# A change to a kernel

A Trainium2 kernel in raw Bass. Each change is traced through the code before it is run; then its result is given, and at the end why.

## The inputs

From the reference program:

~~~python
D_MODEL = 2048
BATCH = 1
SEQ = 256
DEPTH = 1
D_MIX = D_MODEL
D_POOL = D_MIX // 2
POOL_WINDOWS = (2, 4, 8, 16)
N_POOL_GROUPS = len(POOL_WINDOWS)
POOL_GROUP = D_POOL // N_POOL_GROUPS
D_ATTN = D_MIX - D_POOL
HEAD_DIM = 128
N_HEADS = D_ATTN // HEAD_DIM
IDX_HEADS = 16
IDX_DIM = 64
TOPK_MAX = 256
Q_BLOCK = 128
D_FF = 5632
CONV_WIDTH = 3
EPS = 1e-6
D_IN = D_POOL + 3 * D_ATTN + IDX_HEADS * IDX_DIM + IDX_DIM + IDX_HEADS
D_MIX_2 = D_MODEL
CONV_W = D_MIX_2 // 2
CONV_GROUPS = 16
GLA_HEADS = 4
GLA_DV = D_MIX_2 - CONV_W
HEAD_V = GLA_DV // GLA_HEADS
GLA_DK = GLA_DV // 2
HEAD_K = GLA_DK // GLA_HEADS
GATE_RANK = 16
GATE_TAU = 16
CHUNK = 64
CONV_K = 3
D_IN_2 = 3 * CONV_W + 2 * GLA_DK + 2 * GLA_DV + GATE_RANK
_drawn_inputs = setup_inputs
def setup_inputs(seed=0):
    out = dict(first_inputs(seed))
    for name, value in second_inputs(seed + 1).items():
        if name != "x":
            out[name + "_2"] = value
    return out
def setup_inputs(seed=0):
    import zlib
    import numpy as np
    out = dict(_drawn_inputs(seed))
    spreads = {}
    factors = {'pool_scale': 4.679,
     'q_norm_g': 8.0,
     'k_norm_g': 8.0,
     'ffn_norm_g': 4.056,
     'conv_b': 8.0,
     'b_mod_2': 4.57,
     'mix_pre_w_2': 13.27,
     'mix_post_w_2': 40.816,
     'gate_w2_2': 2.964,
     'gate_b_2': 200.0,
     'gla_norm_w_2': 200.0,
     'ffn_pre_w_2': 20.405,
     'ffn_post_w_2': 42.136}
    for name, (base, spread) in spreads.items():
        noise = np.random.default_rng([zlib.crc32(name.encode()), seed]).standard_normal(out[name].shape)
        drawn = base * np.exp(spread * noise) if base else spread * noise
        out[name] = jnp.asarray(drawn.astype(out[name].dtype))
    for name, factor in factors.items():
        out[name] = (out[name] * factor).astype(out[name].dtype)
    return out
~~~

## The kernel

This version passes the check below. Parts that the changes do not touch are left out, as marked.

~~~python
from contextlib import ExitStack
import numpy as np
import concourse.bass as bass
from concourse import mybir
F32 = mybir.dt.float32
F32R = mybir.dt.float32r
ALU = mybir.AluOpType
ACT = mybir.ActivationFunctionType
AX_X = mybir.AxisListType.X
P = 128
D = 2048
S = 256
TT = S // P
KT = D // P
# ... lines 15 to 19 left out
HD = 128
# ... lines 21 to 25 left out
GLA_DV = 256
# ... lines 27 to 31 left out
BLOCK = 512
KC = 4
CHUNK_EL = KC * BLOCK
HALF = CHUNK_EL // 2
RAW_SLOTS = 4
HL_SLOTS = 4
# ... lines 38 to 46 left out
A_ATTN, A_FFN, A_PSC, A_MPRE, A_FPRE, A_MPOST, A_GB, A_QG, A_KG, A_GLA, A_CW = 0, 16, 32, 40, 56, 72, 88, 92, 93, 94, 96
# ... lines 48 to 50 left out
XT_PIECES = ((0, 1), (1, 2), (2, 4), (4, 6), (6, 8), (8, 12), (12, 16))
XT_STARTS = {a: i for i, (a, b) in enumerate(XT_PIECES)}
# ... lines 53 to 120 left out
def two_blocks(nc, consts, x_in, xT_in, cols_in, rests, out, w):
    with ExitStack() as ctx:
# ... lines 123 to 125 left out
        def sem(name):
            if name not in sems:
                sems[name] = ctx.enter_context(nc.semaphore(name))
            return sems[name]
        raw = sb("raw", [P, RAW_SLOTS, CHUNK_EL])
        w_hi = sb("w_hi", [P, HL_SLOTS, HALF], F32R)
        w_lo = sb("w_lo", [P, HL_SLOTS, HALF], F32R)
# ... lines 133 to 168 left out
        def sm(at, n=1):
# ... lines 170 to 183 left out
        xt = reg(4096, 4096).rearrange("p (k s) -> p k s", k=KT)
        gain_first = reg(4096 - KT, KT)
# ... lines 186 to 228 left out
        a_raw = region_r[:, 10240:18432].rearrange("p (k l s) -> p k l s", k=KT, l=2)
# ... lines 230 to 241 left out
        raw_full = [sem(f"raw_full{s}") for s in range(RAW_SLOTS)]
        hi_ready = sem("hi_ready")
        lo_ready = sem("lo_ready")
# ... lines 245 to 247 left out
        act_hi = sem("act_hi")
        act_ready = sem("act_ready")
# ... lines 250 to 259 left out
        FILL = {"in1": 0, "out1": 2, "up1": 3, "in2": 5, "out2": 6, "up2": 7}
# ... lines 261 to 280 left out
        BEFORE_DOWN = {"down1": PH["up1"].pairs[-1], "down2": PH["up2"].pairs[-1]}
# ... lines 282 to 285 left out
        def _(sp):
            def slot_free(n, r=0, stride=16):
# ... lines 288 to 290 left out
                if kind == "g":
                    sp.wait_ge(lo_ready, 2 * (at + 1) + r * stride)
                else:
                    sp.wait_ge(mod_step, at + 1 + r * UNIT_OPS)
            def settled(value):
                return value if type(value) is int else sp.snap(value)
            def load_columns(n, src):
# ... lines 298 to 307 stand in the diff
                             src.rearrange("(k p) n -> p k n", p=P)).then_inc(raw_full[n % RAW_SLOTS], 16)
                if n == 2:
                    load_xT(6)
                if n == 3:
                    sp.dma_start(con[:, 0:C_LVL], consts[:, 0:C_LVL]).then_inc(sem("con_first"), 16)
            def load_xT(i):
                a, b = XT_PIECES[i]
                sp.dma_start(xt[:, a:b, :].rearrange("p k s -> p (k s)"), xT_in[:, KT + S * a:KT + S * b]).then_inc(sem(f"xt_loaded{i}"), 16)
            def load_x():
                sp.wait_ge(sem("sum_spread"), 1)
                for t in range(TT):
                    sp.dma_start(x[:, t, :], x_in[t * P:(t + 1) * P, :]).then_inc(sem("x_loaded"), 16)
            def load_mod(n, c, unit, r):
                src = w["w_mod_2"][bass.ds(settled(unit * BLOCK + c * P + r * BLOCK), P), :]
                slot_free(n, r)
                sp.dma_start(raw[:, n % RAW_SLOTS, :], src).then_inc(raw_full[n % RAW_SLOTS], 16)
            def pairs(name, wt, column, step=0, beside=None):
                ph = PH[name]
                def body(i0, i, r, layout):
                    pair = ph.pairs[i0]
                    for n, kind, at in pair_items(pair):
                        if kind == "g":
                            blk, c = divmod(at - pair.m0, 4)
                            k0 = K_ORDER[name][c] * KC * P
                            src = wt[k0:k0 + KC * P, bass.ds(settled(column(i0, blk) + step * r), BLOCK)]
                            slot_free(n, r)
                            if layout == "S":
                                k0, n0 = c % 2 * 2 * KC * P, column(i0, blk) + S * (c // 2)
                                sp.dma_start(raw[:, n % RAW_SLOTS, :].rearrange("p (k n) -> p k n", k=2 * KC),
                                             wt[k0:k0 + 2 * KC * P, n0:n0 + S].rearrange("(k p) n -> p k n", p=P)).then_inc(
                                                 raw_full[n % RAW_SLOTS], 16)
                                continue
                            load_columns(n, src)
# ... lines 341 to 344 left out
                run_pairs(sp, name, body)
            def down(name, wt):
                ph = PH[name]
                def load(n, kt, r):
                    src = wt[bass.ds(settled(kt * P), P), :]
                    slot_free(n, r)
                    sp.dma_start(raw[:, n % RAW_SLOTS, :], src).then_inc(raw_full[n % RAW_SLOTS], 16)
                for j in range(4):
                    load(ph.n0 + j, j, 0)
                with sp.Fori(0, (FT - 4) // DOWN_BODY) as r:
# ... lines 355 to 359 left out
            def load_rest(name):
                sp.dma_start(REST[name], rests[name]).then_inc(sem(f"rest_{name}"), 16)
            def load_parameters():
                load_rest("in1")
                sp.dma_start(col.rearrange("p n r -> p (n r)"), cols_in).then_inc(sem("cols_loaded"), 16)
                sp.dma_start(con[:, C_LVL:C_N], consts[:, C_LVL:C_N]).then_inc(sem("con_rest"), 16)
                sp.dma_start(c_row[:], w["c_2"].rearrange("(o d) -> o d", o=1).partition_broadcast(P)).then_inc(sem("c_loaded"), 16)
            def load_pool():
                sp.wait_ge(w_used, 2 * (PH["in1"].rest + 1))
                sp.dma_start(pool_w, w["pool_w"].rearrange("g (c p) d -> p g c d", p=P)).then_inc(sem("pool_w_loaded"), 16)
            pairs("in1", w["w_in"], lambda i, blk: IN1_STARTS[i] + BLOCK * blk, beside={RAW_SLOTS + 1: load_parameters, PH["in1"].pairs[2].n0 + 4: load_x, PH["in1"].pairs[2].n0 + 7: load_pool})
            pairs("out1", w["w_out"], lambda i, blk: 1024 * i + BLOCK * blk)
            pairs("up1", w["w_up"], lambda i, blk: BLOCK * i + F * blk, BLOCK)
            sp.wait_ge(sem("pv_done"), 4)
            sp.dma_start(gate_w2, w["gate_w2_2"]).then_inc(sem("gate_loaded"), 16)
# ... lines 375 to 380 left out
            for t in range(TT):
                for n in range(4):
                    cols = slice(BLOCK * n, BLOCK * (n + 1))
                    sp.wait_ge(sem("x_out"), 4 * t + n + 1)
                    sp.dma_start(out[t * P:(t + 1) * P, cols], x[:, t, cols]).then_inc(sem("stored"), 16)
            sp.wait_ge(sem("stored"), 16 * 4 * TT)
        @block.scalar
        def _(act):
            seq = [0]
            def link(ins):
                seq[0] += 1
                ins.then_inc(sem("act_step"), 1)
# ... lines 393 to 401 stand in the diff
                nc.scalar.activation(w_hi[:, hh % HL_SLOTS, :], raw[:, n % RAW_SLOTS, half * HALF:(half + 1) * HALF], ACT.Copy).then_inc(hi_ready, 1)
            def rest_rounds(name, cols):
                act.wait_ge(sem(f"rest_{name}"), 16)
                n_el = KT * cols // 2
                for half in range(2):
                    hh = 2 * PH[name].rest + half
                    act.wait_ge(w_used, hh - HL_SLOTS + 1)
                    nc.scalar.activation(w_hi[:, hh % HL_SLOTS, 0:n_el], REST[name][:, half * n_el:(half + 1) * n_el],
                                         ACT.Copy).then_inc(hi_ready, 1)
            def lead(name, halves=range(4)):
                for h in halves:
                    round_half(PH[name].m0 + h // 2, h % 2)
            def pairs(name, epi, narrow=0, between=None):
                ph = PH[name]
                def body(i0, i, r, layout):
                    pair = ph.pairs[i0]
                    for c in range(8):
# ... lines 419 to 423 left out
                        elif c == 1 and i0 > 0:
# ... lines 425 to 427 left out
                        elif c == 5:
# ... lines 429 to 434 left out
            def low_out_halved(name, i0, blk, sub):
# ... lines 436 to 440 left out
                nc.scalar.activation(low_half_block(name, sub), main(sub).rearrange("p (f l s) -> p f l s", f=2, l=2)[:, :, 1, :],
                                     ACT.Copy).then_inc(sem("halved_low"), 1)
# ... lines 443 to 445 left out
            flat = xt.rearrange("p k s -> p (k s)")
            def square(src, at, total):
                n = src.shape[-1]
                return nc.scalar.activation(flat[:, at:at + n], src, ACT.Square, scale=D ** -0.5, accum_out=sm(total))
# ... lines 450 to 455 left out
            def root_of_last(done, last, rest, dst):
                act.wait_ge(sem(done), 4)
                return nc.scalar.activation(sm(dst), sm(last), ACT.Sqrt, bias=sm(rest))
# ... lines 459 to 462 left out
                act.wait_ge(sem("post_ss"), n + 1)
                root_of_last(f"{('post', 'end')[n // 2]}_sq{n % 2}", LAST + 8 + n, P_RSTD + n, P_SD + n).then_inc(sem("post_sd"), 1)
            def normed_part(p, c):
                act.wait_ge(sem("rstd_ready"), 2 * p)
                cols = slice(BLOCK * c, BLOCK * (c + 1))
                nc.scalar.activation(hn[:, 1, cols], x[:, 1, cols], ACT.Copy, scale=sm(RSTD + 2 * p + 1)).then_inc(sem("hn_act"), 1)
# ... lines 469 to 500 stand in the diff
                                         ACT.Square).then_inc(sem("x_squared"), 1)
            def deviation_row():
                act.wait_ge(sem("sum_spread"), 1)
                nc.scalar.activation(rstd_row[0], side(3)[:, 0:S], ACT.Sqrt, bias=sm(EPS_AT), scale=1.0 / D).then_inc(sem("sd_row"), 1)
            def fill_up(k, gain):
                act.wait_ge(sem("turned"), k + 1)
                for kk in range(2):
                    kt = 2 * k + kk
                    nc.scalar.activation(xt_up[:, kt, :], side(k % 4)[:, S * kk:S * (kk + 1)], ACT.Copy,
                                         scale=gain[:, kt:kt + 1]).then_inc(sem("xt_up"), 1)
                act.wait_ge(sem("xt_up"), 2 * k + 2)
                nc.scalar.activation(a_raw_up[:, 2 * k:2 * k + 2, 0, :], xt_up[:, 2 * k:2 * k + 2, :], ACT.Copy).then_inc(act_hi, 1)
            def rstd_to_row():
                act.wait_ge(sem("rstd_spread"), 1)
                nc.scalar.activation(rstd_row[1], side(0)[:, 0:S], ACT.Copy).then_inc(sem("rstd_out"), 1)
            def scaled_hi(n, src, k):
                act.wait_ge(sem("xt_scaled"), 8 * n + k + 1)
                nc.scalar.activation(a_hi[:, 2 * k:2 * k + 2, :], src[:, 2 * k:2 * k + 2, :], ACT.Copy).then_inc(act_hi, 1)
            def norm(p, name, scale, shift=None):
                def evict(k):
                    act.wait_ge(sem("turned"), 8 * (p - 1) + k + 1)
                    for kk in range(2):
                        kt = 2 * k + kk
                        ins = nc.scalar.activation(xt[:, kt, :], turn_bank(p, k)[:, S * kk:S * (kk + 1)], ACT.Identity,
# ... lines 525 to 528 left out
                for k in range(KT // 2):
                    if shift is None:
                        act.wait_ge(sem("turned"), 8 * (p - 1) + k + 1)
                        for kk in range(2):
                            kt = 2 * k + kk
                            ins = nc.scalar.activation(a_hi[:, kt, :], turn_bank(p, k)[:, S * kk:S * (kk + 1)], ACT.Copy,
                                                       scale=scale[:, kt:kt + 1])
                    elif k == 0:
                        for kk in range(2):
                            act.wait_ge(sem("xt_dve"), 5 * (p - 2) + kk + 1)
                            ins = nc.scalar.activation(a_hi[:, kk, :], xt[:, kk, :], ACT.Copy)
# ... lines 540 to 547 left out
                    ins.then_inc(act_hi, 1)
# ... lines 549 to 552 left out
            def split_mixed(src, kts):
                for k in kts:
                    at = 2 * (k % 4)
                    nc.scalar.activation(a_hi[:, 2 * k:2 * k + 2, :], src[:, at:at + 2, :], ACT.Copy).then_inc(act_hi, 1)
            def epi_z(ph, blk, i0, i, r):
# ... lines 558 to 561 left out
                nc.scalar.activation(z[:, bass.ds(2 * i + blk, 1), :].rearrange("p b n -> p (b n)"), main(blk), ACT.Copy).then_inc(epi_done, 1)
            def epi_none(ph, blk, i0, i, r):
                pass
            def low_out(q, ph, blk, i0, i, r):
# ... lines 566 to 569 left out
                nc.scalar.activation(up_low[blk], quad(blk).rearrange("p (f l s) -> p f l s", f=4, l=2)[:, :, 1, :],
                                     ACT.Copy).then_inc(sem("up_low"), 1)
            def last_tap(q, ph, blk, i0, i, r, tiles):
                layer = q + 1
                dst = (c_gate, c_val)[blk]
# ... lines 575 to 587 left out
            def up(name, q, between=None):
                ph = PH[name]
                def body(i0, i, r, layout):
                    pair = ph.pairs[i0]
                    for c in range(8):
                        blk = c // 4
                        ended = (ph, 0, i0, i, r) if blk else (ph, 1, i0 - 1, i - 1, r)
                        for half in range(2):
# ... lines 596 to 598 left out
                            if i0 == 0 and blk == 0:
                                continue
# ... lines 601 to 609 left out
            def down(name, q, up_name):
                ph, ended = PH[name], (PH[up_name], 1, 10, 10, 0)
                def split_g(j, kt):
                    nc.scalar.activation(a_hi[:, j % 4, :], g[:, bass.ds(kt, 1), :].rearrange("p f s -> p (f s)"),
                                         ACT.Copy).then_inc(sem("g_hi"), 1)
# ... lines 615 to 618 left out
                lead(name, range(3))
                low_out(q, *ended)
                lead(name, range(3, 4))
# ... lines 622 to 630 left out
                        act.wait_ge(w_used, 2 * (ph.m0 + j + 1) + 16 * r)
                        split_g(j, r * DOWN_BODY + (4 + j))
                        for half in range(2):
                            round_half(ph.m0 + 4 + j, half, r, 32 if ph.unit is None else 48)
            def load_table(n):
                nc.scalar.activation(sm(SPARE + n - 1), ones[:, 0:1], ACT.Sqrt)
            def conditioning():
# ... lines 638 to 643 stand in the diff
            def rectify(n):
                K = P * (n // 8 + 1)
                act.wait_ge(sem("is_done"), n + 1)
                if n >= 2:
                    act.wait_ge(sem("relu_used"), n - 1)
                nc.scalar.activation(relu_buf[:, n % 2, :, 0:K], side(n % 4).rearrange("p (j s) -> p j s", j=2)[:, :, 0:K],
                                     ACT.Relu).then_inc(sem("relu_ready"), 1)
            def qk_out(n):
                dst, wcol = ((kT, colA(A_KG)), (qT, colA(A_QG)))[n // 4]
                b, t = divmod(n % 4, 2)
                act.wait_ge(sem("qk_turned"), n + 1)
                nc.scalar.activation(dst[:, 4 * b:4 * b + 4, t * P:(t + 1) * P], side(n % 4).rearrange("p (h s) -> p h s", h=4),
                                     ACT.Copy, scale=wcol).then_inc(sem("qkT_ready"), 1)
# ... lines 657 to 661 left out
            def probs_out(u):
                act.wait_ge(sem("p_turned"), u + 1)
                nc.scalar.activation(pT[u], side(u % 3), ACT.Copy).then_inc(sem("pT_ready"), 1)
            def attn_out(n):
                t, hg, b, _ = ATTEND[n]
                act.wait_ge(sem("pv_done"), n + 1)
                nc.scalar.activation(yT_attn[:, 4 * hg:4 * hg + 4, t * P:(t + 1) * P], side(b).rearrange("p (h s) -> p h s", h=4),
                                     ACT.Copy).then_inc(sem("yT_attn_ready"), 1)
            def pool_out(e):
                act.wait_ge(sem("pool_mixed"), e + 1)
                for f in (2 * e, 2 * e + 1):
                    nc.scalar.activation(yT_pool[:, f, :], pool_bank(e)[:, S * (f % 2):S * (f % 2 + 1)], ACT.Copy,
                                         scale=colA(A_PSC + f)).then_inc(sem("yT_pool_ready"), 1)
            def mixer1(at):
# ... lines 676 to 684 left out
                if 7 <= at < 10:
                    for k in SCALED[at - 7]:
                        scaled_hi(0, xt, k)
                if at == 11:
                    nc.scalar.activation(sm(SPARE), ones[:, 0:1], ACT.Sqrt)
                if at == 12:
                    act.wait_ge(sem("widx_turned"), 1)
                    nc.scalar.activation(sm(WIDX, TT * IDX_HEADS), side(2, TT * IDX_HEADS), ACT.Copy).then_inc(sem("widx_ready"), 1)
# ... lines 693 to 754 left out
            act.wait_ge(epi_done, blocks_before("up1"))
# ... lines 756 to 780 left out
            def row_out(q):
                act.wait_ge(sem("gains_ready"), q + 1)
                with nc.allow_non_contiguous_dma(reason="a vector from columns to a row"):
                    act.dma_start(rows[q].rearrange("(k p) -> p k", p=P), sm(GP, KT)).then_inc(sem("row_out"), 16)
# ... lines 785 to 787 left out
            def mixer2(at):
# ... lines 789 to 791 left out
                if at == 8:
                    act.wait_ge(sem("gate_loaded"), 16)
                    act.wait_ge(sem("stack_zero"), 1)
                    for row in (0, 64):
                        nc.scalar.activation(w_stack[row:row + GATE_RANK, :], gate_w2, ACT.Copy).then_inc(sem("gate_hi"), 1)
                if at == 10:
                    act.wait_ge(w_used, 2 * (PH["in2"].rest + 1))
                    for row in (0, 32):
                        nc.scalar.activation(a_stack[row:row + GATE_RANK, :], side(0)[0:GATE_RANK, 0:S], ACT.Copy).then_inc(sem("alrT_hi"), 1)
# ... lines 801 to 819 left out
                if at in (39, 43):
                    b = (at - 39) // 4
                    act.wait_ge(sem("ccx_ready"), b + 1)
                    for f in range(4 * b, 4 * b + 4):
                        nc.scalar.activation(cx[:, f, :], cc[:, f, :], ACT.Copy, scale=colA(A_CW + 16 + f)).then_inc(sem("mix_tap"), 1)
                if at == 39:
                    act.wait_ge(sem("o_done"), 1)
                    nc.scalar.activation(o_gla.rearrange("p t h e -> p (t h e)"), ps[:, SIDE:SIDE + 2048], ACT.Copy).then_inc(sem("o_out"), 1)
# ... lines 828 to 843 left out
            nc.scalar.activation(a_first[:, :, 0, :], yT_gla[:, 0:2, :], ACT.Copy).then_inc(act_hi, 1)
# ... lines 845 to 889 left out
        def _(dve):
# ... lines 891 to 896 left out
            def low_half(m, half, r=0):
                n, hh = RAW_OF[m], 2 * m + half
                dve.wait_ge(hi_ready, hh + 1 + r * 16)
                v.tensor_tensor(w_lo[:, hh % HL_SLOTS, :], raw[:, n % RAW_SLOTS, half * HALF:(half + 1) * HALF],
                                w_hi[:, hh % HL_SLOTS, :].bitcast(F32), ALU.subtract).then_inc(lo_ready, 1)
            def rest_lows(name, cols):
                n_el = KT * cols // 2
                for half in range(2):
                    hh = 2 * PH[name].rest + half
                    dve.wait_ge(hi_ready, hh + 1)
                    v.tensor_tensor(w_lo[:, hh % HL_SLOTS, 0:n_el], REST[name][:, half * n_el:(half + 1) * n_el],
                                    w_hi[:, hh % HL_SLOTS, 0:n_el].bitcast(F32), ALU.subtract).then_inc(lo_ready, 1)
            def lead(name, halves=range(4)):
                for h in halves:
                    low_half(PH[name].m0 + h // 2, h % 2)
            def mod_chunk(k, r):
                n, c = RAW_OF_MOD[k], k % 4
                dve.wait_ge(raw_full[n % RAW_SLOTS], 16 * (n // RAW_SLOTS + 1) + r * 48)
# ... lines 915 to 969 left out
            def norm(p, name, scale, shift=None):
                f = FILL[name]
                def lows(k):
                    if shift is not None and k == 0:
                        dve.wait_ge(sem("shifted_hi"), p - 1)
                        v.tensor_tensor(a_lo[:, 0, :], xt[:, 0, :], a_hi[:, 0, :].bitcast(F32), ALU.subtract).then_inc(sem("shifted_lo"), 1)
                        dve.wait_ge(act_hi, 8 * f + 1)
                        v.tensor_tensor(a_lo[:, 1, :], xt[:, 1, :], a_hi[:, 1, :].bitcast(F32), ALU.subtract).then_inc(act_ready, 1)
                        return
                    dve.wait_ge(act_hi, 8 * f + k + 1)
# ... lines 980 to 990 left out
                    ins.then_inc(act_ready, 1)
# ... lines 992 to 1018 left out
            def split_mixed(name, src, kts, done):
                for n, k in enumerate(kts):
                    at = 2 * (k % 4)
                    dve.wait_ge(act_hi, 8 * FILL[name] + done + n + 1)
                    v.tensor_tensor(a_lo[:, 2 * k:2 * k + 2, :], src[:, at:at + 2, :], a_hi[:, 2 * k:2 * k + 2, :].bitcast(F32),
                                    ALU.subtract).then_inc(act_ready, 1)
# ... lines 1025 to 1046 left out
            def tap(q, ph, blk, i0, i, r, j):
                row = ((4, 5), (7, 8))[q][j]
                shift = 2 - j
                dst = (c_gate, c_val)[blk]
# ... lines 1051 to 1091 left out
            def down(name, q, up_name):
                ph, up_ph = PH[name], PH[up_name]
                def split_g(j, kt, r):
                    dve.wait_ge(sem("g_hi"), FT * q + j + 1 + DOWN_BODY * r)
                    v.tensor_tensor(a_lo[:, j % 4, :], g[:, bass.ds(kt, 1), :].rearrange("p f s -> p (f s)"),
                                    a_hi[:, j % 4, :].bitcast(F32), ALU.subtract).then_inc(sem("g_split"), 1)
                for j in range(4):
                    split_g(j, j, 0)
                lead(name, range(3))
                up_add(q, up_ph, 1, 10, 10, 0)
                lead(name, range(3, 4))
# ... lines 1103 to 1110 left out
                with dve.Fori(0, (FT - 4) // DOWN_BODY) as r:
                    for n, kind, at in down_items(ph):
                        if kind == "m":
                            mod_chunk(at, r)
                            continue
                        split_g(at - ph.m0, r * DOWN_BODY + (at - ph.m0), r)
                        for half in range(2):
                            low_half(at, half, r)
            def fill_first(name):
# ... lines 1120 to 1150 stand in the diff
                link(v.tensor_tensor(squares[:, at:at + 1024], squares[:, at:at + 1024], squares[:, at + 1024:at + 2048], ALU.add))
                if n:
                    link(v.tensor_tensor(squares[:, 0:1024], squares[:, 0:1024], squares[:, 2048:3072], ALU.add))
                    v.tensor_tensor(squares[:, 0:BLOCK], squares[:, 0:BLOCK], squares[:, BLOCK:2 * BLOCK], ALU.add).then_inc(sem("squares_added"), 1)
            def first_rstd():
                dve.wait_ge(sem("sd_row"), 1)
# ... lines 1157 to 1160 left out
            def scaled(n, src, k):
                dve.wait_ge(sem("rstd_out"), n + 1)
                if n == 0:
                    for kt in (2 * k, 2 * k + 1):
                        ins = v.scalar_tensor_tensor(out=xt[:, kt, :], in0=xt[:, kt, :], scalar=gain_first[:, kt:kt + 1], in1=rstd_row[0],
# ... lines 1166 to 1168 left out
                v.tensor_tensor(src[:, 2 * k:2 * k + 2, :], src[:, 2 * k:2 * k + 2, :], rstd_row[n].unsqueeze(1).to_broadcast([P, 2, S]),
                                ALU.mult).then_inc(sem("xt_scaled"), 1)
            def scaled_lo(n, src, k):
                dve.wait_ge(act_hi, 8 * (FILL[("in1", "up1")[n]] + 1) + k + 1)
                v.tensor_tensor(a_lo[:, 2 * k:2 * k + 2, :], src[:, 2 * k:2 * k + 2, :], a_hi[:, 2 * k:2 * k + 2, :].bitcast(F32),
                                ALU.subtract).then_inc(act_ready, 1)
            def fill_up(k):
                dve.wait_ge(act_hi, 8 * FILL["up1"] + k + 1)
                v.tensor_tensor(a_raw_up[:, 2 * k:2 * k + 2, 1, :], xt_up[:, 2 * k:2 * k + 2, :],
                                a_raw_up[:, 2 * k:2 * k + 2, 0, :].bitcast(F32), ALU.subtract).then_inc(act_ready, 1)
# ... lines 1179 to 1189 left out
            def index_sum(n):
                t, b = divmod(n, 8)
# ... lines 1192 to 1220 left out
            def soft_shift(u):
# ... lines 1222 to 1229 left out
                v.tensor_tensor(s, s, sm(MX, nh).unsqueeze(2).to_broadcast([P, nh, K]), ALU.subtract).then_inc(sem("sm_ready"), 1)
# ... lines 1231 to 1237 left out
            def mixer1(at):
# ... lines 1239 to 1275 left out
                if at in (19, 26):
                    n = (at - 19) // 7
                    dve.wait_ge(sem("qk_sq"), n + 1)
                    src = (kT, qT)[n].rearrange("p h s -> p (h s)").rearrange("p (n d) -> p n d", d=HD)
# ... lines 1280 to 1282 left out
                if at in (25, 27, 28):
                    first = {25: 1, 27: 3, 28: 5}[at]
# ... lines 1285 to 1311 left out
            dve.wait_ge(w_used, 2 * PH["up1"].m0)
# ... lines 1313 to 1329 left out
            def scales(at, wcols, first):
                dve.wait_ge(sem("modc_ready"), first // 4 + 4)
# ... lines 1332 to 1366 left out
            def level_diff(n):
# ... lines 1368 to 1372 left out
                else:
                    v.tensor_copy(xg[:, :, P:S], bb[:, :, P:S])
                    v.tensor_tensor(xg[:, :, 0:P], bb[:, :, 0:P], bb[:, :, P - 1:P].to_broadcast([P, GLA_HEADS, P]),
                                    ALU.subtract).then_inc(sem("lvl_diff"), 1)
                    return
                v.tensor_tensor(reg(A1, 1024).rearrange("p (c s) -> p c s", s=2 * s), b4,
                                b4[:, :, s - 1:s].to_broadcast([P, 512 // s, 2 * s]), ALU.subtract).then_inc(sem("lvl_diff"), 1)
# ... lines 1380 to 1453 left out
            def gains(wcols, first):
                dve.wait_ge(sem("modc_ready"), first // 4 + 4)
                if first > 32:
                    dve.wait_ge(sem("row_out"), 16)
                v.tensor_tensor(sm(GP, KT), modc[:, first:first + KT], wcols, ALU.mult).then_inc(sem("gains_ready"), 1)
            def mixer2(at):
                if at == 9:
                    dve.wait_ge(sem("gate_hi"), 2)
                    v.tensor_tensor(w_stack[32:32 + GATE_RANK, :], gate_w2, w_stack[0:GATE_RANK, :].bitcast(F32),
                                    ALU.subtract).then_inc(sem("gate_lo"), 1)
                if at == 10:
                    dve.wait_ge(sem("alrT_hi"), 2)
                    v.tensor_tensor(a_stack[64:64 + GATE_RANK, :], side(0)[0:GATE_RANK, 0:S], a_stack[0:GATE_RANK, :].bitcast(F32),
                                    ALU.subtract).then_inc(sem("alrT_ready"), 1)
# ... lines 1468 to 1494 left out
            dve.wait_ge(act_hi, 8 * FILL["out2"] + 1)
            v.tensor_tensor(a_first[:, :, 1, :], yT_gla[:, 0:2, :], a_first[:, :, 0, :].bitcast(F32), ALU.subtract).then_inc(act_ready, 1)
# ... lines 1497 to 1563 left out
        def _(pool):
# ... lines 1565 to 1573 left out
            for n, win_size in enumerate(WINDOWS):
# ... lines 1575 to 1586 left out
                gp.tensor_tensor(dT[:, 2 * n:2 * n + 2, :], mean, u, ALU.subtract).then_inc(sem("d_ready"), 1)
# ... lines 1588 to 1600 left out
        def _(pe):
            mmul = nc.tensor.matmul
            def three(dst, lhs_hi, lhs_lo, rhs_hi, rhs_lo, start, stop):
                mmul(dst, lhs_hi, rhs_hi, start=start, stop=False, skip_group_check=True)
                mmul(dst, lhs_hi, rhs_lo, start=False, stop=False, skip_group_check=True)
                return mmul(dst, lhs_lo, rhs_hi, start=False, stop=stop, skip_group_check=True)
            def rest(name, cols):
                a = a_raw if name == "in1" else a_hl
                for half in range(2):
                    hh = 2 * PH[name].rest + half
                    pe.wait_ge(lo_ready, hh + 1)
                    for kk in range(KT // 2):
                        kt = KT // 2 * half + kk
                        wc = slice(kk * cols, (kk + 1) * cols)
                        mm = three(side(0)[0:cols, 0:S], w_hi[:, hh % HL_SLOTS, wc], w_lo[:, hh % HL_SLOTS, wc], a[:, kt, 0, :],
                                   a[:, kt, 1, :], kt == 0, kt == KT - 1)
                    mm.then_inc(w_used, 1)
            def half_T(dst, hh, kts, first, last, tiles=range(TT), a=None):
                for kk, kt in enumerate(kts):
                    hi, lo = (a_hi[:, kt, :], a_lo[:, kt, :]) if a is None else (a[:, kk, 0, :], a[:, kk, 1, :])
                    for t in tiles:
                        tok = slice(t * P, (t + 1) * P)
                        wc = slice(kk * BLOCK, (kk + 1) * BLOCK)
                        mm = three(dst[:, t * BLOCK:(t + 1) * BLOCK], hi[:, tok], lo[:, tok],
                                   w_hi[:, hh % HL_SLOTS, wc], w_lo[:, hh % HL_SLOTS, wc],
                                   first and kk == 0, last and kk == len(kts) - 1)
                return mm
            def half_W(dst, hh, kts, first, last, pair_done=None):
                a = a_hl if hh >= 16 else a_raw
                for kk, kt in enumerate(kts):
                    if pair_done and kk:
                        pe.wait_ge(act_ready, pair_done)
# ... lines 1633 to 1639 stand in the diff
                    for ft in range(4):
                        wc = slice(kk * BLOCK + ft * P, kk * BLOCK + (ft + 1) * P)
                        mm = three(dst[:, ft * S:(ft + 1) * S], w_hi[:, hh % HL_SLOTS, wc], w_lo[:, hh % HL_SLOTS, wc],
                                   a[:, kt, 0, :], a[:, kt, 1, :], first and kk == 0 and ft % 2 == 0, last and kk == len(kts) - 1)
                return mm
            def first_tile(dst):
                def four(weights, l, start):
                    for ft in range(4):
                        mmul(dst[:, ft * S:(ft + 1) * S], weights[:, 0, ft * P:(ft + 1) * P], a_raw[:, 0, l, :], start=start and ft % 2 == 0,
                             stop=False, skip_group_check=True)
                pe.wait_ge(sem("hi_tile"), 1)
                pe.wait_ge(sem("w_tile"), 1)
                four(w_hi, 0, True)
                pe.wait_ge(sem("first_ready"), 1)
                four(w_hi, 1, False)
                pe.wait_ge(sem("w_tile_low"), 1)
                four(w_lo, 0, False)
            def half_M(dst, hh, kts, first, last, r, a=a_hl, bank_free=None, pair_done=None):
                def columns(kk, ft):
                    return slice(kk * BLOCK + ft * P, kk * BLOCK + (ft + 1) * P)
                def rounded():
                    tiles = [(kk, ft) for kk in range(len(kts)) for ft in range(4)]
                    if bank_free:
                        tiles.sort(key=lambda tile: tile[1] == 3)
                    for n, (kk, ft) in enumerate(tiles):
                        if pair_done and n == 4:
                            pe.wait_ge(act_ready, pair_done)
                        if bank_free and n == 6:
                            pe.wait_ge(epi_done, bank_free)
                        mm = mmul(dst[:, BLOCK * ft:BLOCK * (ft + 1)], w_hi[:, hh % HL_SLOTS, columns(kk, ft)],
                                  a[:, kts[kk], :, :].rearrange("p l s -> p (l s)"), start=first and kk == 0,
                                  stop=last and kk == len(kts) - 1, skip_group_check=True)
                    return mm
                def remaining():
                    pe.wait_ge(lo_ready, hh + 1 + 16 * r)
                    for kk, kt in enumerate(kts):
                        for ft in range(4):
                            mm = mmul(dst[:, BLOCK * ft + S:BLOCK * (ft + 1)], w_lo[:, hh % HL_SLOTS, columns(kk, ft)], a[:, kt, 0, :],
                                      start=False, stop=False, skip_group_check=True)
                    return mm
                if hh % 2 == 0:
                    rounded()
                    return remaining()
                remaining()
                return rounded()
            def half_S(dst, hh, kts, first, last):
                def columns(kk, ft):
                    return slice(kk * S + ft * P, kk * S + (ft + 1) * P)
                def rounded():
                    for kk, kt in enumerate(kts):
                        for ft in range(2):
                            mm = mmul(dst[:, BLOCK * ft:BLOCK * (ft + 1)], w_hi[:, hh % HL_SLOTS, columns(kk, ft)],
                                      a_hl[:, kt, :, :].rearrange("p l s -> p (l s)"), start=first and kk == 0,
                                      stop=last and kk == len(kts) - 1, skip_group_check=True)
                    return mm
                def remaining():
                    pe.wait_ge(lo_ready, hh + 1)
                    for kk, kt in enumerate(kts):
                        for ft in range(2):
                            mm = mmul(dst[:, BLOCK * ft + S:BLOCK * (ft + 1)], w_lo[:, hh % HL_SLOTS, columns(kk, ft)], a_hi[:, kt, :],
                                      start=False, stop=False, skip_group_check=True)
                    return mm
                if hh % 2 == 0:
                    rounded()
                    return remaining()
                remaining()
                return rounded()
            def by_tokens(name, pair):
                for t in range(TT):
                    for c in (2, 3):
                        for half in range(2):
                            hh = 2 * (pair.m0 + 4 + c) + half
                            if t == 0:
                                pe.wait_ge(lo_ready, hh + 1)
# ... lines 1714 to 1723 left out
            def pairs(name, narrow=0, between=None, summed=None, norm=None):
                ph = PH[name]
                f = FILL[name]
                def body(i0, i, r, layout):
                    pair = ph.pairs[i0]
                    for blk in range(2):
                        b = pair.b0 + blk
                        if layout == "M":
                            n = summed + 2 * i0 + blk
                            if name == "up1" and i0 == 0 and blk == 0:
                                pe.wait_ge(epi_done, pair.b0 - 1)
                                pe.wait_ge(sem("x1_new"), 1)
                            elif i0 == 0:
# ... lines 1737 to 1739 left out
                        elif b >= 2:
                            pe.wait_ge(epi_done, b - 1 + 2 * r)
                        if layout == "T" and blk == 0 and (halved(name, i0 - 1) or i0 == 0 and name == "out2"):
                            pe.wait_ge(sem("halved_first"), halved_before("in2" if name == "out2" else name, 6 if name == "out2" else i0, 0))
                        if layout == "S" and halved_before(name, i0, blk):
                            pe.wait_ge(sem("halved_first"), halved_before(name, i0, blk))
                        tail = name in ("out1", "out2") and i0 == 1 and blk == 1
# ... lines 1747 to 1759 stand in the diff
                                if layout == "S":
                                    if c == 2 and half == 0:
                                        pe.wait_ge(epi_done, b)
                                    kts = [2 * KC * (c % 2) + KC * half + kk for kk in range(KC)]
                                    mm = half_S(main(c // 2), hh, kts, c % 2 + half == 0, c % 2 + half == 2)
                                elif layout == "M":
                                    early = name == "up1" and i0 == 0
                                    mm = half_M(quad(blk), hh, kts, begin, end, r, a_raw_up if early else a_hl,
                                                pair.b0 if early and blk == 0 and begin else None, pair_done)
                                elif name == "out2" and begin:
                                    mm = half_T(main(blk), hh, kts, begin, end, a=a_first)
                                elif layout == "W":
# ... lines 1772 to 1775 left out
                                if norm is not None and i0 == 0 and blk == 0 and c < 2:
                                    for k in LATE[norm][2 * c + half]:
                                        if norm == 1:
                                            turn_block(k)
                                            continue
# ... lines 1781 to 1791 left out
            def down(name, q):
                ph = PH[name]
                def half_down(j, half, r, tiles=range(TT)):
                    hh = 2 * (ph.m0 + j) + half
                    pe.wait_ge(lo_ready, hh + 1 + 16 * r)
                    for t in tiles:
                        for n in range(2):
                            at = t * D + half * HALF + n * BLOCK
                            tok = slice(t * P, (t + 1) * P)
                            wc = slice(n * BLOCK, (n + 1) * BLOCK)
                            mm = three(ps[:, at:at + BLOCK], a_hi[:, j % 4, tok], a_lo[:, j % 4, tok], w_hi[:, hh % HL_SLOTS, wc],
# ... lines 1803 to 1825 left out
                for t in range(TT):
                    tok = slice(t * P, (t + 1) * P)
                    for n in range(4):
                        bank = ps[:, t * D + n * BLOCK:t * D + (n + 1) * BLOCK]
                        wc = slice(n % 2 * BLOCK, (n % 2 + 1) * BLOCK)
                        for j in last:
# ... lines 1832 to 1835 left out
                            if t == 0 and n % 2 == 0:
                                pe.wait_ge(lo_ready, 2 * (ph.m0 + j) + n // 2 + 1)
# ... lines 1838 to 1851 left out
            def turn_block(k):
                pe.wait_ge(epi_done, blocks_before("out1") + (k // 2 + 1 if k < 6 else 4))
                if k >= 4:
                    pe.wait_ge(act_ready, 8 * FILL["up1"] + k - 3)
# ... lines 1856 to 1860 left out
            def turn(p, t, ks):
                for k in ks:
                    if t == 0:
                        pe.wait_ge(sem("hn_dve"), 4 * (p - 2) + (3 if p == 3 and k > 3 else k // 4 + 1))
                        if turned_there(p, k) >= 0:
                            pe.wait_ge(act_ready, 8 * (0, 0, 5, 7)[p] + turned_there(p, k) + 1)
# ... lines 1867 to 2026 left out
            def mixer2(at):
# ... lines 2028 to 2038 left out
                if at == 37:
                    pe.wait_ge(sem("lvl_sum"), len(LEVELS))
                    sc = reg(A5, 1024).rearrange("p (h t i) -> p h t i", h=GLA_HEADS, t=TT)
                    for t in range(TT):
                        for h in range(GLA_HEADS):
                            dst = side(2 * t, 1024)[:, GLA_DV * h:GLA_DV * (h + 1)]
# ... lines 2045 to 2081 left out
def kernel(**inputs):
# ... lines 2083 to 2097 left out
    xT_in = dram("in_xT", np.concatenate([columns(v["attn_norm_g"]), by_rows_of_tiles(x.reshape(S, D).T)], axis=1))
# ... lines 2099 to 2107 left out
~~~

## The check

Each version is built for the chip and then run in the instruction-level simulator with its race detector on. The run must end, and the outputs must be finite and agree with the reference within bounds. A version can fail by a data race, a semaphore race, a deadlock, NaN or inf, wrong values, a read of memory that it has not written, or a refusal by the build. The simulator fills memory that was never written with NaN and refuses most reads of bytes that still belong to an earlier tile. The race detector takes semaphore waits and drains, with what follows from them, as order. Queue order serves between TensorE's matmuls and transposes, except in the row-tile case below; on another engine it does not order a compute instruction's write after an earlier compute instruction's read, whatever the distance. It also counts as data races, when nothing orders them, two engines on one PSUM bank and 32-partition quadrant, reads included; two matmuls from different row tiles of one tiling mode into one bank and quadrant; and two Pool instructions in which different Q7 cores both read or both write the same 16 partitions, the cores being counted from each operand's start partition. A wait on an engine's compute instruction covers its earlier compute instructions. Most reads of SBUF or PSUM bytes last written under another tensor's name are refused, padding included.

## Change 1, to the kernel above

~~~diff
--- before.py
+++ after.py
@@ -298,10 +298,11 @@
                 if n < 2:
                     dst = raw[:, n, :].rearrange("p (k n) -> p k n", k=KC)
                     src = src.rearrange("(k p) n -> p k n", p=P)
-                    for kk in ((0, 1), (1, 2)) if n == 0 else ((0, 2),):
-                        sp.dma_start(dst[:, slice(*kk), :], src[:, slice(*kk), :]).then_inc(sem(f"raw_part{n}{kk[0]}"), 16)
-                        load_xT({(0, 1): 1, (1, 2): 2, (0, 2): 4}[kk])
-                    sp.dma_start(dst[:, 2:4, :], src[:, 2:4, :]).then_inc(raw_full[n], 16)
+                    for kk in range(3 - n):
+                        sp.dma_start(dst[:, kk, :], src[:, kk, :]).then_inc(sem(f"raw_part{n}{kk}"), 16)
+                    if n == 1:
+                        load_xT(4)
+                    sp.dma_start(dst[:, 3 - n:4, :], src[:, 3 - n:4, :]).then_inc(raw_full[n], 16)
                     load_xT(3 + 2 * n)
                     return
                 sp.dma_start(raw[:, n % RAW_SLOTS, :].rearrange("p (k n) -> p k n", k=KC),
@@ -393,9 +394,7 @@
                 act.wait_ge(sem("act_step"), seq[0])
             def round_half(m, half, r=0, raw_add=0):
                 n, hh = RAW_OF[m], 2 * m + half
-                if hh == 2:
-                    act.wait_ge(sem("raw_part10"), 16)
-                elif half == 0 or hh in (1, 3):
+                if half == 0 or hh == 3:
                     act.wait_ge(raw_full[n % RAW_SLOTS], 16 * (n // RAW_SLOTS + 1) + r * raw_add)
                 if hh >= HL_SLOTS:
                     act.wait_ge(w_used, hh - HL_SLOTS + 1 + r * 16)
@@ -469,32 +468,26 @@
             def fill_first(name):
                 def rounded(kt):
                     return nc.scalar.activation(a_raw[:, kt, 0, :], xt[:, kt, :], ACT.Copy, scale=gain_first[:, kt:kt + 1])
-                first = slice(0, BLOCK)
-                act.wait_ge(sem("xt_loaded0"), 16)
-                rounded(0).then_inc(sem("hi_tile"), 1)
-                act.wait_ge(sem("raw_part00"), 16)
-                nc.scalar.activation(w_hi[:, 0, first], raw[:, 0, first], ACT.Copy).then_inc(sem("w_tile"), 1)
-                act.wait_ge(sem("raw_part01"), 16)
-                nc.scalar.activation(w_hi[:, 0, BLOCK:HALF], raw[:, 0, BLOCK:HALF], ACT.Copy).then_inc(hi_ready, 1)
-                act.wait_ge(sem("xt_loaded1"), 16)
-                rounded(1).then_inc(act_hi, 1)
-                act.wait_ge(raw_full[0], 16)
-                for kk in range(2):
+                for kt in range(6):
+                    h, kk = divmod(kt, 2)
+                    if kt == 3:
+                        act.wait_ge(raw_full[0], 16)
+                    else:
+                        act.wait_ge(sem(f"raw_part{kt // 4}{kt % 4}"), 16)
                     part = slice(BLOCK * kk, BLOCK * (kk + 1))
-                    nc.scalar.activation(w_hi[:, 1, part], raw[:, 0, HALF + BLOCK * kk:HALF + BLOCK * (kk + 1)],
+                    nc.scalar.activation(w_hi[:, h, part], raw[:, h // 2, BLOCK * (kt % 4):BLOCK * (kt % 4 + 1)],
                                          ACT.Copy).then_inc(hi_ready if kk else sem("w_tile"), 1)
-                    if kk == 0:
-                        act.wait_ge(sem("xt_loaded2"), 16)
-                    rounded(2 + kk).then_inc(act_hi if kk else sem("hi_tile"), 1)
-                for k in range(2, KT // 2):
-                    if k == 2:
-                        lead(name, (k,))
+                    if kt == 0:
+                        continue
+                    if kt in XT_STARTS:
+                        act.wait_ge(sem(f"xt_loaded{XT_STARTS[kt]}"), 16)
+                    rounded(kt).then_inc(act_hi if kk else sem("hi_tile"), 1)
+                for k in range(3, KT // 2):
                     if 2 * k in XT_STARTS:
                         act.wait_ge(sem(f"xt_loaded{XT_STARTS[2 * k]}"), 16)
                     rounded(2 * k)
                     rounded(2 * k + 1).then_inc(act_hi, 1)
-                    if k > 2:
-                        lead(name, (k,))
+                    lead(name, (k,))
             def squares_of_x(pairs_of_k):
                 for k in pairs_of_k:
                     nc.scalar.activation(squares[:, BLOCK * k:BLOCK * (k + 1)], xt[:, 2 * k:2 * k + 2, :].rearrange("p k s -> p (k s)"),
@@ -638,6 +631,9 @@
                 act.wait_ge(sem("c_loaded"), 16)
                 nc.scalar.activation(c_row[:], c_row[:], ACT.Silu).then_inc(sem("c_act"), 1)
             act.dma_start(region[:, 4096 - KT:4096 + S], xT_in[:, 0:KT + S]).then_inc(sem("xt_loaded0"), 16)
+            for i in (1, 2):
+                a, b = XT_PIECES[i]
+                act.dma_start(xt[:, a:b, :].rearrange("p k s -> p (k s)"), xT_in[:, KT + S * a:KT + S * b]).then_inc(sem(f"xt_loaded{i}"), 16)
             act.wait_ge(sem("eps_set"), 1)
             nc.scalar.activation(sm(SD + 8), sm(EPS_AT), ACT.Sqrt)
             fill_first("in1")
@@ -1120,31 +1116,25 @@
                 def remaining(kt):
                     return v.scalar_tensor_tensor(out=a_raw[:, kt, 1, :], in0=xt[:, kt, :], scalar=gain_first[:, kt:kt + 1],
                                                   in1=a_raw[:, kt, 0, :].bitcast(F32), op0=ALU.mult, op1=ALU.subtract)
-                first = slice(0, BLOCK)
-                for h in range(2):
-                    at = HALF * h
-                    if h == 0:
-                        dve.wait_ge(sem("hi_tile"), 1)
-                        remaining(0).then_inc(sem("first_ready"), 1)
-                    dve.wait_ge(sem("w_tile"), h + 1)
-                    v.tensor_tensor(w_lo[:, h, first], raw[:, 0, at:at + BLOCK], w_hi[:, h, first].bitcast(F32),
-                                    ALU.subtract).then_inc(sem("w_tile_low"), 1)
-                    if h == 1:
-                        dve.wait_ge(sem("hi_tile"), 2)
-                        remaining(2).then_inc(sem("first_ready"), 1)
-                    dve.wait_ge(hi_ready, h + 1)
-                    v.tensor_tensor(w_lo[:, h, BLOCK:HALF], raw[:, 0, at + BLOCK:at + HALF], w_hi[:, h, BLOCK:HALF].bitcast(F32),
-                                    ALU.subtract).then_inc(lo_ready, 1)
-                    dve.wait_ge(act_hi, h + 1)
-                    remaining(2 * h + 1).then_inc(act_ready, 1)
-                for k in range(2, KT // 2):
-                    if k == 2:
-                        lead(name, (k,))
+                dve.wait_ge(sem("xt_loaded0"), 16)
+                v.tensor_scalar(a_raw[:, 0, 0, :], xt[:, 0, :], gain_first[:, 0:1], None, ALU.mult).then_inc(sem("hi_tile"), 1)
+                dve.wait_ge(sem("hi_tile"), 1)
+                remaining(0).then_inc(sem("first_ready"), 1)
+                for kt in range(6):
+                    h, kk = divmod(kt, 2)
+                    dve.wait_ge(hi_ready if kk else sem("w_tile"), h + 1)
+                    part = slice(BLOCK * kk, BLOCK * (kk + 1))
+                    v.tensor_tensor(w_lo[:, h, part], raw[:, h // 2, BLOCK * (kt % 4):BLOCK * (kt % 4 + 1)], w_hi[:, h, part].bitcast(F32),
+                                    ALU.subtract).then_inc(lo_ready if kk else sem("w_tile_low"), 1)
+                    if kt == 0:
+                        continue
+                    dve.wait_ge(act_hi if kk else sem("hi_tile"), h + 1)
+                    remaining(kt).then_inc(act_ready if kk else sem("first_ready"), 1)
+                for k in range(3, KT // 2):
                     dve.wait_ge(act_hi, k + 1)
                     remaining(2 * k)
                     remaining(2 * k + 1).then_inc(act_ready, 1)
-                    if k > 2:
-                        lead(name, (k,))
+                    lead(name, (k,))
             def add_squares(n):
                 at = 2048 * n
                 dve.wait_ge(sem("x_squared"), 4 * (n + 1))
@@ -1633,7 +1623,7 @@
                     if hh == 0 and kk == 0:
                         first_tile(dst)
                         continue
-                    if hh < 2:
+                    if hh < 3:
                         pe.wait_ge(lo_ready if kk else sem("first_ready"), hh + 1)
                         if kk:
                             pe.wait_ge(act_ready, hh + 1)
@@ -1747,13 +1737,13 @@
                         for c in range(2 if tail else BLOCK_CHUNKS):
                             for half in range(2):
                                 hh = 2 * (pair.m0 + 4 * blk + c) + half
-                                if hh > 1:
+                                if hh > 2:
                                     pe.wait_ge(hi_ready if layout in ("M", "S") and half == 0 else lo_ready, hh + 1 + 16 * r)
                                 pair_done = None
                                 if norm in (2, 3) and i0 + blk + c + half == 0:
                                     pair_done = 8 * f + 1
                                     pe.wait_ge(sem("shifted_lo"), norm - 1)
-                                elif hh > 1 and blk == 0 and (i0 == 0 or name in ("in1", "up1") and i0 == 1):
+                                elif hh > 2 and blk == 0 and (i0 == 0 or name in ("in1", "up1") and i0 == 1):
                                     pe.wait_ge(act_ready, 8 * (f + i0) + 2 * c + half + 1)
                                 kts = [KC * K_ORDER[name][c] + 2 * half + kk for kk in range(2)]
                                 begin, end = c + half == 0, c == BLOCK_CHUNKS - 1 and half == 1
~~~

### Trace

1. The hunks in order.
 - SP `load_columns`: chunk 0 becomes three one-tile DMAs on `raw_part00/01/02` plus tile 3 on `raw_full[0]`. Chunk 1 becomes `raw_part10/11` plus tiles 2 and 3 on `raw_full[1]`. The x^T pieces 1 and 2 leave SP, and piece 4 stays within n == 1.
 - ACT `round_half`: the `raw_part10` branch goes.
 - ACT `fill_first`: a loop over kt 0 to 5 replaces the unrolled lead. Tile 0 of `a_raw` and the wait on `xt_loaded0` go.
 - ACT preamble: pieces 1 and 2 are issued on ACT's queue after the piece-0 DMA.
 - DVE `fill_first`: it waits for `xt_loaded0`, writes `a_raw[:, 0, 0, :]`, increments `hi_tile`, then loops over kt 0 to 5.
 - PE `half_W`: split waits for `hh < 3`. PE `pairs`: generic waits for `hh > 2`.

2. Do the raw pieces match their waits? For n=0, `range(3)` gives names 00, 01, 02, and `dst[:, 3:4]` goes to `raw_full[0]`. For n=1, `range(2)` gives 10, 11, and `dst[:, 2:4]` goes to `raw_full[1]`. ACT takes kt=0,1,2 on 00, 01, 02, kt=3 on `raw_full[0]`, and kt=4,5 on `raw_part10` and `raw_part11`. The later `lead(name, (3,))` is hh=3, and `if half == 0 or hh == 3` waits for `raw_full[1]` at 16. Each `raw_full` still gets 16 for its first fill, so later fills keep their counts.

3. Are all x^T pieces loaded once? SP issues 3 at n=0, 4 and 5 at n=1, and 6 at n=2. ACT issues 0, 1, 2. `XT_STARTS` is {0:0, 1:1, 2:2, 4:3, 6:4, 8:5, 12:6}. The ACT loop waits for pieces 1, 2, 3 at kt=1, 2, 4, and the tail loop waits for 4, 5, 6 at k=3, 4, 6. All the `xt` tiles ACT rounds are covered.

4. Slices of the new loops. At kt=5, h=2, kk=1, the source is `raw[:, 1, 512:1024]` and the target `w_hi[:, 2, 512:1024]`. At kt=3, it is `raw[:, 0, 1536:2048]` into `w_hi[:, 1, 512:1024]`. DVE uses the same slices. These agree with HALF = 1024. The new `tensor_scalar` has an SBUF input, a per-partition SBUF scalar and an SBUF output, which VectorE can take.

5. Counts at the PE. `w_tile` and `hi_ready` reach 3 over kt 0 to 5. `lo_ready` is 3 after kt=5. `act_hi` and `act_ready` are incremented at kt=1, 3, 5 and reach 3. `first_ready` is 1 from tile 0, then 2 and 3 at kt=2 and 4. For hh=2, kk=0, the PE waits for `first_ready` 3. DVE increments that after its w_lo part and after its waits on `w_tile` 3 and `hi_tile` 3. For kk=1, `lo_ready` 3 and `act_ready` 3 stand after kt=5. hh=3 uses `lo_ready` 4 and `act_ready` 4, supplied by `lead(name, (3,))` and k=3. No deadlock follows: ACT does not wait on DVE within these six trips, and DVE waits only in ACT's order.

6. Which waits went with the removed ACT block? `act.wait_ge(sem("xt_loaded0"), 16)` went with `rounded(0)`. That DMA writes `region[:, 4096 - KT:4096 + S]`, columns 4080 to 4351: the 16 gains (`gain_first = reg(4096 - KT, KT)`) and tile 0. Does ACT still read the gains? At kt=1, `rounded(1)` is `activation(..., xt[:, 1, :], ACT.Copy, scale=gain_first[:, 1:2])`, so it reads column 4081.

 ACT's waits before that read are `eps_set`, `raw_part00`, `raw_part01` and `xt_loaded1`. None is the semaphore of the piece-0 DMA. DVE's wait on `xt_loaded0` cannot help, since ACT takes no wait on any DVE increment after it. The setter of `eps_set` is in a line left out, but ACT passes that wait in the preamble, where it was never the cover for piece 0.

7. Can the wait on `xt_loaded1` stand for piece 0, both being on ACT's queue? The Trainium skill's page "DMA: Bandwidth & Descriptors" says completion is not FIFO per issuing engine, and that the ordering an author has is the completion semaphore. The same page says the increment is a strongly ordered write behind earlier writes of that SDMA engine. Both DMAs span 128 partitions, so each should use all 16 engines, and on silicon the full 16 of piece 1 may well imply piece 0's data. The check's detector takes semaphore waits and drains as order. "A wait on an engine's compute instruction covers its earlier compute instructions" speaks of engine instructions, not of separate DMAs. The read of `gain_first` against the DMA write is therefore unordered on the printed lines, whatever the timing. That stays a finding, with the crediting of same-queue DMAs as its uncertainty.

8. `hi_tile` now has two writers. DVE increments once after `a_raw[:, 0, 0, :]`, while ACT increments at kt=2 and kt=4. Can ACT's first come before DVE's? Within `fill_first`, by kt=2, ACT has waited on `raw_part00` to `raw_part02`, `xt_loaded1` and `xt_loaded2`, none from DVE. So `pe.wait_ge(sem("hi_tile"), 1)` and DVE's `dve.wait_ge(sem("hi_tile"), 1)` can each be met by either engine's increment.

 If ACT's comes first, PE's `four(w_hi, 0, True)` may read tile 0 before DVE wrote it, and `remaining(0)` loses its proof that the previous DVE write has finished. Ordinary timing favours DVE, since it needs only piece 0, so values would probably be right. Formally it is a semaphore race. The waits for 2 and 3 still cover the ACT tiles that they guard: neither value can be reached without ACT's kt=2, respectively kt=4, increment.

9. Remaining reads. PE's `first_tile` waits for `w_tile` 1 before the high weight, `first_ready` 1 before the low activation and `w_tile_low` 1 before `w_lo`. Extra `w_tile_low` increments come from DVE in order, so value 1 always means kt=0. DVE reads `xt[:, kt, :]` after `act_hi` or `hi_tile` from ACT, which followed the piece's own wait. DVE's gain reads are closed by its own `xt_loaded0` wait.

10. Weighing. Deadlock, wrong slices and unwritten weights are closed by steps 2 to 5. Two faults stand: the unordered gain read at ACT's kt=1, present on every schedule, and the ambiguous `hi_tile` value 1, arising at ACT's kt=2. The gain read is met first in ACT's program and rests on a plainly missing wait, so a data race is the forecast. A semaphore race is the near alternative if two DMAs on one queue are credited with order.

Verdict before the run: it fails with a data race (chance of passing: 12 in 100).

### Result

The version failed with a semaphore race.

~~~text
SemaphoreRace: Activation (I-1116) increments semaphore 138:hi_tile from 1 to 2 and is not ordered after DVE (I-3761)'s wait for it >= 1, which can be met by DVE (I-3759) (incremented it to 1) and also by this update: on hardware the wait may pass after either.
~~~

## Trying a fix

Step 8 found this. I-3759 is DVE's `tensor_scalar` into `a_raw[:, 0, 0, :]`, I-3761 is `remaining(0)` with its wait on `hi_tile` at 1, and I-1116 is ACT's `rounded(2)`. DVE's increment needs its own ordered counter: `first_ready` is written by DVE alone. Step 6's missing `xt_loaded0` wait is mended too.

~~~diff
--- before.py
+++ after.py
@@ -479,4 +479,5 @@
                                          ACT.Copy).then_inc(hi_ready if kk else sem("w_tile"), 1)
                     if kt == 0:
+                        act.wait_ge(sem("xt_loaded0"), 16)
                         continue
                     if kt in XT_STARTS:
@@ -1118,6 +1119,6 @@
                                                   in1=a_raw[:, kt, 0, :].bitcast(F32), op0=ALU.mult, op1=ALU.subtract)
                 dve.wait_ge(sem("xt_loaded0"), 16)
-                v.tensor_scalar(a_raw[:, 0, 0, :], xt[:, 0, :], gain_first[:, 0:1], None, ALU.mult).then_inc(sem("hi_tile"), 1)
-                dve.wait_ge(sem("hi_tile"), 1)
+                v.tensor_scalar(a_raw[:, 0, 0, :], xt[:, 0, :], gain_first[:, 0:1], None, ALU.mult).then_inc(sem("first_ready"), 1)
+                dve.wait_ge(sem("first_ready"), 1)
                 remaining(0).then_inc(sem("first_ready"), 1)
                 for kt in range(6):
@@ -1129,5 +1130,5 @@
                     if kt == 0:
                         continue
-                    dve.wait_ge(act_hi if kk else sem("hi_tile"), h + 1)
+                    dve.wait_ge(act_hi if kk else sem("hi_tile"), h + kk)
                     remaining(kt).then_inc(act_ready if kk else sem("first_ready"), 1)
                 for k in range(3, KT // 2):
@@ -1625,5 +1626,5 @@
                         continue
                     if hh < 3:
-                        pe.wait_ge(lo_ready if kk else sem("first_ready"), hh + 1)
+                        pe.wait_ge(lo_ready if kk else sem("first_ready"), hh + (1 if kk else 2))
                         if kk:
                             pe.wait_ge(act_ready, hh + 1)
@@ -1638,8 +1639,8 @@
                         mmul(dst[:, ft * S:(ft + 1) * S], weights[:, 0, ft * P:(ft + 1) * P], a_raw[:, 0, l, :], start=start and ft % 2 == 0,
                              stop=False, skip_group_check=True)
-                pe.wait_ge(sem("hi_tile"), 1)
+                pe.wait_ge(sem("first_ready"), 1)
                 pe.wait_ge(sem("w_tile"), 1)
                 four(w_hi, 0, True)
-                pe.wait_ge(sem("first_ready"), 1)
+                pe.wait_ge(sem("first_ready"), 2)
                 four(w_hi, 1, False)
                 pe.wait_ge(sem("w_tile_low"), 1)
~~~

`hi_tile` now has ACT as its only writer, with values 1 and 2 at kt=2 and 4. `first_ready` has DVE alone, with values 1 to 4: high tile 0, low tile 0, kt=2, kt=4. The PE waits for 1, 2, 3 and 4 match. ACT waits for piece 0 before its first gain read. No semaphore is added. The remaining risk is a left-out use of either counter, or an unseen fault that the race hid. Chance of passing: 84 in 100.

The patched version passed the check.

The pass confirms that no race is left on `hi_tile` and that the shifted `first_ready` counts agree; the patched version was not run on a chip. The patch cures the fault and gives up no part of the change. On the chip, its `xt_loaded0` wait on ACT is more order than needed, since `xt_loaded1` at 16 already covers piece 0. The pass does not show whether the checker needs it.

## Why change 1 failed

The rule that decides comes from how the detector treats a wait for at least a count: an increment that the wait did not count, but that could meet it in place of a counted one, must be ordered after the wait, or after the increments it counted. ACT's was ordered after neither. Before the change ACT was the only writer of `hi_tile`, because `rounded(0)` ran there, so its second increment always followed its first.

A chip could be harmed. If ACT came first, PE could read tile 0 unwritten, and `remaining(0)` would lose its guard. The Trainium skill's page "VectorE: DVE Perf Modes" says DRAIN does not make a same-engine read after write safe. Such a schedule needs DVE to lag; it was not run.

The trace in hindsight. Step 8 found the fault. Step 6 is right that no ACT wait before the gain read names piece 0's semaphore. The error is in step 7, which concluded that the gain read `scale=gain_first[:, kt:kt + 1]` is unordered, and in step 10, which ranked it above `hi_tile` and called it "present on every schedule".

Step 7 had already quoted the fact that closes that suspicion. The semaphore increment lands only after every earlier write from the same SDMA engine. Pieces 0 and 1 both go out on ACT's queue, in that order, over 128 partitions. By the page "DMA: Bandwidth & Descriptors", 128 partitions give k = 16, so `xt_loaded1` at 16 covers piece 0 on every engine. The example in that page's warning about completion order is a later DMA that uses fewer engines.

The patched version adds the `xt_loaded0` wait, so its pass does not show whether the checker would have accepted the read without it. The failing run named only `hi_tile`. Step 7 assumed, from the check's wording, that the checker would not grant the order. With the gain read closed on the chip, step 8's race is the fault that remains, and it is the one that the run named.

To carry over. When a change moves one of a semaphore's increments to another engine, check for each wait value whether the other engine's increments could meet it first. Before ranking a missing DMA wait as certain, work out whether a full-count wait for a later DMA of the same queue, over the same SDMA engines, already covers it on the chip.
